# A change to a kernel

A Trainium2 kernel in Tile for eight cores. Each change is traced through the code before it is run; then its result is given, and at the end why.

## The inputs

From the reference program:

~~~python
D_MODEL = 1024
BATCH = 1
SEQ = 256
DEPTH = 2
N_MIXERS = 2
MOBA_HEADS = 16
MOBA_HEAD_DIM = D_MODEL // MOBA_HEADS
MOBA_BLOCK = 256
MOBA_TOPK = 3
MOBA_QCHUNK = 128
GMLP_EXPAND = 6
GMLP_DV = GMLP_EXPAND * D_MODEL // 2
GMLP_GROUPS = 8
GMLP_GROUP_DIM = GMLP_DV // GMLP_GROUPS
GMLP_CHUNK = 128
MOE_GROUPS = 8
MOE_EXPERTS_PER_GROUP = 8
MOE_EXPERTS = MOE_GROUPS * MOE_EXPERTS_PER_GROUP
MOE_TOPK = 2
MOE_D_EXPERT = D_MODEL // 4
MOE_ROW_BLOCK = 128
LN_EPS = 1e-5
DEEPNORM_ALPHA = (2.0 * DEPTH) ** 0.25
DEEPNORM_BETA = (8.0 * DEPTH) ** -0.25
N_MOBA_LAYERS = (DEPTH + 1) // 2
N_GMLP_LAYERS = DEPTH // 2
kernel_name = "hybrid_moba_gmlp_hmoe_deepnorm"
_drawn_inputs = setup_float32
def setup_float32(seed: int = 0) -> dict:
    key = jax.random.key(0)
    ks = jax.random.split(key, 24)
    D, E, F = D_MODEL, MOE_EXPERTS, MOE_D_EXPERT
    nrm = lambda k, shape, s: jax.random.normal(k, shape, jnp.float32) * s
    return {
        "x": nrm(ks[0], (BATCH, SEQ, D), 1.0),
        "moba_w_qkv": nrm(ks[1], (N_MOBA_LAYERS, D, 3 * D), D ** -0.5),
        "moba_w_o": nrm(ks[2], (N_MOBA_LAYERS, D, D), D ** -0.5 * DEEPNORM_BETA),
        "gmlp_w_in": nrm(ks[3], (N_GMLP_LAYERS, D, 2 * GMLP_DV), D ** -0.5),
        "gmlp_b_in": nrm(ks[4], (N_GMLP_LAYERS, 2 * GMLP_DV), 0.02),
        "gmlp_ln_g": 1.0 + nrm(ks[5], (N_GMLP_LAYERS, GMLP_DV), 0.02),
        "gmlp_ln_b": nrm(ks[6], (N_GMLP_LAYERS, GMLP_DV), 0.02),
        "gmlp_w_s": nrm(ks[7], (N_GMLP_LAYERS, GMLP_GROUPS, GMLP_CHUNK, GMLP_CHUNK), GMLP_CHUNK ** -0.5),
        "gmlp_b_s": 1.0 + nrm(ks[8], (N_GMLP_LAYERS, GMLP_GROUPS, GMLP_CHUNK), 0.02),
        "gmlp_w_out": nrm(ks[9], (N_GMLP_LAYERS, GMLP_DV, D), GMLP_DV ** -0.5 * DEEPNORM_BETA),
        "ln1_g": 1.0 + nrm(ks[10], (DEPTH, D), 0.02),
        "ln1_b": nrm(ks[11], (DEPTH, D), 0.02),
        "ln2_g": 1.0 + nrm(ks[12], (DEPTH, D), 0.02),
        "ln2_b": nrm(ks[13], (DEPTH, D), 0.02),
        "moe_w_grp": nrm(ks[14], (DEPTH, D, MOE_GROUPS), D ** -0.5),
        "moe_b_grp": nrm(ks[15], (DEPTH, MOE_GROUPS), 0.01),
        "moe_w_rt": nrm(ks[16], (DEPTH, D, E), D ** -0.5),
        "moe_b_rt": nrm(ks[17], (DEPTH, E), 0.01),
        "moe_w1": nrm(ks[18], (DEPTH, E, D, F), D ** -0.5),
        "moe_w3": nrm(ks[19], (DEPTH, E, D, F), D ** -0.5),
        "moe_w2": nrm(ks[20], (DEPTH, E, F, D), F ** -0.5 * DEEPNORM_BETA),
    }
def setup_float32(seed=0):
    import zlib
    import numpy as np
    out = dict(_drawn_inputs(seed))
    spreads = {}
    factors = {'gmlp_b_in': 7.782,
     'gmlp_ln_g': 38.866,
     'gmlp_ln_b': 37.2,
     'gmlp_b_s': 28.008,
     'moe_b_grp': 27.353,
     'moe_b_rt': 23.525}
    for name, (base, spread) in spreads.items():
        noise = np.random.default_rng([zlib.crc32(name.encode()), seed]).standard_normal(out[name].shape)
        drawn = base * np.exp(spread * noise) if base else spread * noise
        out[name] = __import__('jax').numpy.asarray(drawn.astype(out[name].dtype))
    for name, factor in factors.items():
        out[name] = (out[name] * factor).astype(out[name].dtype)
    return out
def setup_inputs():
    return {k: jnp.asarray(v).astype(jnp.bfloat16) for k, v in setup_float32(0).items()}
~~~

## The kernel

This version passes the check below. Lines that stand in the diff are not repeated here, as marked.

~~~python
import numpy as np
import ml_dtypes
import concourse.bass as bass
from concourse import mybir
BF = mybir.dt.bfloat16
F32 = mybir.dt.float32
AF = mybir.ActivationFunctionType
OP = mybir.AluOpType
# ... lines 9 to 15 stand in the diff
CORES = ("core_a", "core_b", "hbm")
def input_shard_spec():
    return {
        "moba_w_o": (None, CORES, None),
        "gmlp_ln_g": (None, CORES),
        "gmlp_ln_b": (None, CORES),
        "gmlp_w_s": (None, CORES, None, None),
        "gmlp_b_s": (None, CORES, None),
        "gmlp_w_out": (None, CORES, None),
        "moe_w1": (None, CORES, None, None),
        "moe_w3": (None, CORES, None, None),
        "moe_w2": (None, CORES, None, None),
    }
def kernel(tc, ins, outs):
    nc = tc.nc
    out = outs[0]
    MM = nc.tensor.matmul
    V = nc.vector
    A = nc.scalar
    i = np.arange(P)
    eye = (i[:, None] == i[None, :]).astype(np.float32)
    upper = (i[:, None] < i[None, :]).astype(np.float32)
    mask = np.where(i[None, :] <= i[:, None], 0.0, -1e30).astype(np.float32)
    tri = (i[None, :] <= i[:, None]).astype(np.float32)
    ones = np.ones((P, P), np.float32)
    qsel = np.zeros((P, P), np.float32)
    for q in range(4):
# ... lines 43 to 58 stand in the diff
        py = ctx.enter_context(tc.psum_pool(name="psY", bufs=1))
        ps = ctx.enter_context(tc.psum_pool(name="psS", bufs=2))
        def bank(dt=F32, n=512):
            return pp.tile([P, n if dt == F32 else 1024], dt, name="bk", tag="A")
        def small(dt=F32):
            return ps.tile([P, 512 if dt == F32 else 1024], dt, name="sm", tag="S")
        xn = sp.tile([P, 2, 1024], BF, name="xn", tag="xn")
        for h in range(2):
# ... lines 67 to 73 stand in the diff
        mask_c = cb[:, 256:384]
        tri_c = cb[:, 384:512]
        ones_c = cb[:, 512:640]
# ... lines 77 to 96 stand in the diff
        wr = cp.tile([P, 2, 8, 72], BF, name="wr")
        br = cp.tile([1, 2, 72], BF, name="br")
        for l in range(2):
            nc.gpsimd.dma_start(out=wr[:, l, :, 0:8], in_=ins["moe_w_grp"][l].rearrange("(k p) c -> p k c", p=P))
# ... lines 101 to 107 stand in the diff
        nc.gpsimd.dma_start(out=bu_row[:], in_=ins["gmlp_b_in"][:, bass.ds(pid_g * 384, 384)])
        lgb = cp.tile([2, 384], BF, name="lgb")
        nc.gpsimd.dma_start(out=lgb[0:1, :], in_=ins["gmlp_ln_g"][:, :])
        brow = cp.tile([2, 384], BF, name="brow")
        V.memset(brow[:], 1.0)
        nc.gpsimd.dma_start(out=brow[0:1, :], in_=ins["gmlp_ln_b"][:, :])
        w1row = cp.tile([2, 128], BF, name="w1row")
        nc.gpsimd.dma_start(out=w1row[1:2, :], in_=ins["gmlp_b_s"][0])
        wsn = cp.tile([P, 128], BF, name="wsn")
        nc.gpsimd.dma_start(out=wsn[:], in_=ins["gmlp_w_s"][0, 0])
        lnp = cp.tile([P, 8, 256], BF, name="lnp")
        for j in range(4):
# ... lines 120 to 131 stand in the diff
                cc.wait_inc(cc.sems[0], inc, acquire=[dst])
        def reduce_scatter(part, nm):
            rs = sp.tile([P, 8, 256], BF, name="rs_" + nm, tag="rs", bufs=1)
            exch(rs[:], part[:].rearrange("p h d -> p (h d)"), rearrange="R (S t) (g f) -> S (g t) R f", sizes=dict(g=8, t=16))
            acc = small()
            for r in range(8):
                MM(acc[:, 0:256], lhsT=ident, rhs=rs[:, r, :], start=(r == 0), stop=(r == 7))
            return acc
        def layer_norm(acc, xres, g, b, nm):
            xr = sp.tile([P, 256], F32, name="xr_" + nm, tag="xr", bufs=2)
            st = sp.tile([P, 2], F32, name="st_" + nm, tag="st", bufs=2)
            V.scalar_tensor_tensor(out=xr[:], in0=xres[:], scalar=ALPHA, in1=acc[:, 0:256], op0=OP.mult, op1=OP.add, accum_out=st[:, 0:1])
            junk = sp.tile([P, 256], F32, name="junk_" + nm, tag="junk", bufs=2)
            A.activation(out=junk[:], in_=xr[:], func=AF.Square, accum_out=st[:, 1:2])
            s = small()
            MM(s[:, 0:2], lhsT=blk_c, rhs=st[:], start=True, stop=True)
            mv = sp.tile([P, 4], F32, name="mv_" + nm, tag="mv", bufs=2)
            V.tensor_tensor(out=mv[:, 0:2], in0=s[:, 0:2], in1=epsv_c, op=OP.add)
            V.scalar_tensor_tensor(out=mv[:, 2:3], in0=mv[:, 0:1], scalar=mv[:, 0:1], in1=mv[:, 1:2], op0=OP.mult, op1=OP.subtract, reverse1=True)
            nc.gpsimd.tensor_tensor(out=mv[:, 3:4], in0=mv[:, 2:3], in1=half_c[:, 0:1], op=OP.pow)
            t = sp.tile([P, 256], F32, name="lt_" + nm, tag="lt", bufs=2)
            V.scalar_tensor_tensor(out=t[:], in0=xr[:], scalar=mv[:, 0:1], in1=g, op0=OP.subtract, op1=OP.mult)
            y = sp.tile([P, 256], BF, name="y_" + nm)
            V.scalar_tensor_tensor(out=y[:], in0=t[:], scalar=mv[:, 3:4], in1=b, op0=OP.mult, op1=OP.add)
            return y
        def own_T(y, nm):
            pt = small(BF)
            for fh in range(2):
                nc.tensor.transpose(pt[:, fh * 128:(fh + 1) * 128], y[:, fh * 128:(fh + 1) * 128], ident)
            yT = sp.tile([P, 2, 4, 2, 16], BF, name="yT_" + nm)
            for fh in range(2):
# ... lines 163 to 168 stand in the diff
        for g in range(4):
            b = bank(BF)
            for kk in range(2):
                k = g * 2 + kk
                for h in range(2):
                    nc.tensor.transpose(b[:, (kk * 2 + h) * 128:(kk * 2 + h + 1) * 128], xn[:, h, k * 128:(k + 1) * 128], ident)
            (V.tensor_copy if g % 2 == 0 else A.copy)(xT[:, 2 * g:2 * g + 2, :], b[:, 0:512].rearrange("p (k n) -> p k n", k=2))
        qk = sp.tile([P, 2, 256], BF, name="qk")
        b = bank()
        for s in range(2):
            for k in range(8):
                MM(b[:, s * 256:(s + 1) * 256], lhsT=wq[:, k, s, :], rhs=xT[:, k, :], start=(k == 0), stop=(k == 7))
        V.tensor_copy(qk[:], b[:].rearrange("p (s n) -> p s n", s=2))
        vv = sp.tile([P, 2, 128], BF, name="vv")
        b = bank()
        for h in range(2):
            for k in range(8):
                MM(b[:, h * 128:(h + 1) * 128], lhsT=xT[:, k, h * 128:(h + 1) * 128], rhs=wq[:, k, 2, :], start=(k == 0), stop=(k == 7))
        A.copy(vv[:], b[:, 0:256].rearrange("p (s n) -> p s n", s=2))
        sc = []
        mx = sp.tile([P, 4], F32, name="mx")
        sums = sp.tile([P, 4], F32, name="sums")
        for a in range(2):
            b = bank()
            sl = slice(a * 64, a * 64 + 64)
            MM(b[:, 0:128], lhsT=qk[sl, 0, 0:128], rhs=qk[sl, 1, 0:128], start=True, stop=False)
            MM(b[:, 0:128], lhsT=ident, rhs=mask_c, start=False, stop=True)
            MM(b[:, 128:384], lhsT=qk[sl, 0, 128:256], rhs=qk[sl, 1, 0:256], start=True, stop=False)
            MM(b[:, 256:384], lhsT=ident, rhs=mask_c, start=False, stop=True)
            V.tensor_reduce(out=mx[:, 2 * a:2 * a + 1], in_=b[:, 0:128], axis=AX.X, op=OP.max)
            V.tensor_reduce(out=mx[:, 2 * a + 1:2 * a + 2], in_=b[:, 128:384], axis=AX.X, op=OP.max)
            sc.append(b)
        nmx = sp.tile([P, 4], F32, name="nmx")
        V.tensor_scalar(out=nmx[:], in0=mx[:], scalar1=-0.125, scalar2=None, op0=OP.mult)
        pm = sp.tile([P, 2, 384], BF, name="pm")
        for a in range(2):
            for qi, cs in enumerate([slice(0, 128), slice(128, 384)]):
                c = 2 * a + qi
                A.activation(out=pm[:, a, cs], in_=sc[a][:, cs], func=AF.Exp, bias=nmx[:, c:c + 1], scale=0.125, accum_out=sums[:, c:c + 1])
        rin = sp.tile([P, 4], F32, name="rin")
        V.reciprocal(rin[:], sums[:])
        pTs = sp.tile([P, 2, 384], BF, name="pTs")
        for a in range(2):
            for qi, cs in enumerate([slice(0, 128), slice(128, 384)]):
                c = 2 * a + qi
                V.tensor_scalar(out=pm[:, a, cs], in0=pm[:, a, cs], scalar1=rin[:, c:c + 1], scalar2=None, op0=OP.mult)
            b = bank(BF)
            for j in range(3):
                nc.tensor.transpose(b[:, j * 128:(j + 1) * 128], pm[:, a, j * 128:(j + 1) * 128], ident)
            (V.tensor_copy if a == 0 else A.copy)(pTs[:, a, :], b[:, 0:384])
        ob = bank()
        for a in range(2):
            vs = slice(a * 64, a * 64 + 64)
            MM(ob[vs, 0:128], lhsT=vv[:, 0, vs], rhs=pTs[:, a, 0:128], start=True, stop=True)
            MM(ob[vs, 128:256], lhsT=vv[:, 0, vs], rhs=pTs[:, a, 128:256], start=True, stop=False)
            MM(ob[vs, 128:256], lhsT=vv[:, 1, vs], rhs=pTs[:, a, 256:384], start=False, stop=True)
        oT = sp.tile([P, 256], BF, name="oT")
        V.tensor_copy(oT[:], ob[:, 0:256])
        part = sp.tile([P, 2, 1024], BF, name="part0", tag="part", bufs=2)
        for h in range(2):
            for c in range(2):
                b = bank()
                MM(b[:], lhsT=oT[:, h * 128:(h + 1) * 128], rhs=wo[:, c * 512:(c + 1) * 512], start=True, stop=True)
                evac_part(part, h, c, b[:], h * 2 + c)
        acc = reduce_scatter(part, "a0")
        x1 = layer_norm(acc, xo, lnp[:, 0, :], lnp[:, 2, :], "l0a")
        def moe(l, y, weights):
            xg_n = sp.tile([P, 2, 1024], BF, name=f"xnat{l}", tag="xnat", bufs=1)
            exch(xg_n[:].rearrange("p h d -> p (h d)"), y[:], repeat="R (g t) f -> S (R t) (g f)", sizes=dict(g=8, t=16))
            yT = own_T(y, f"m{l}")
            lg = small()
            T = 32
            for k in range(8):
                MM(lg[0:T, 0:72], lhsT=yT[:, k % 2, (k // 2) * 32:(k // 2) * 32 + 32], rhs=wr[:, l, k, :], start=(k == 0), stop=False)
            MM(lg[0:T, 0:72], lhsT=ones_c[0:1, 0:T], rhs=br[:, l, :], start=False, stop=True)
            L = sp.tile([T, 72], F32, name=f"L{l}", tag="L")
            V.tensor_copy(L[:], lg[0:T, 0:72])
            r = sp.tile([T, 8], F32, name=f"r{l}", tag="r")
            V.tensor_reduce(out=r[:, 0:1], in_=L[:, 0:8], axis=AX.X, op=OP.max)
            V.tensor_scalar(out=r[:, 1:2], in0=r[:, 0:1], scalar1=-1.0, scalar2=None, op0=OP.mult)
            eg = sp.tile([T, 8], F32, name=f"eg{l}", tag="eg")
            A.activation(out=eg[:], in_=L[:, 0:8], func=AF.Exp, bias=r[:, 1:2], accum_out=r[:, 2:3])
            oh = sp.tile([T, 8], F32, name=f"oh{l}", tag="oh")
            V.tensor_scalar(out=oh[:], in0=L[:, 0:8], scalar1=r[:, 0:1], scalar2=None, op0=OP.is_equal)
            sel = sp.tile([T, 8, 8], F32, name=f"sel{l}", tag="sel")
            V.tensor_tensor(out=sel[:], in0=L[:, 8:72].rearrange("p (g e) -> p e g", g=8), in1=oh[:].unsqueeze(1).broadcast_to([T, 8, 8]), op=OP.mult)
            el = sp.tile([T, 8], F32, name=f"el{l}", tag="el")
            V.tensor_reduce(out=el[:], in_=sel[:], axis=AX.X, op=OP.add)
            t8 = sp.tile([T, 8], F32, name=f"t8{l}", tag="t8")
            V.max(out=t8[:], in_=el[:])
# ... lines 259 to 345 stand in the diff
        nc.tensor.transpose(b[:, 0:128], wsm[:], ident)
        wsT = cp.tile([P, 128], BF, name="wsT")
        V.tensor_copy(wsT[:], b[:, 0:128])
        b = small()
        MM(b[0:1, 0:128], lhsT=ones_c[:, 0:1], rhs=wsT[:], start=True, stop=True)
        w1f = cp.tile([1, 128], F32, name="w1f")
        V.tensor_copy(w1f[:], b[0:1, 0:128])
        w1hi = cp.tile([1, 128], BF, name="w1hi")
        V.tensor_copy(w1hi[:], w1f[:])
        w1lo = cp.tile([1, 128], BF, name="w1lo")
        V.tensor_tensor(out=w1lo[:], in0=w1f[:], in1=w1hi[:], op=OP.subtract)
        bsr = cp.tile([1, 128], BF, name="bsr")
        nc.gpsimd.dma_start(out=bsr[:], in_=ins["gmlp_b_s"][0])
        bias = cp.tile([P, 3, 128], F32, name="bias")
        b = bank()
        for kt in range(3):
            ks = slice(kt * 128, kt * 128 + 128)
            MM(b[:, ks], lhsT=brow[0:1, ks], rhs=w1hi[:], start=True, stop=False)
            MM(b[:, ks], lhsT=brow[0:1, ks], rhs=w1lo[:], start=False, stop=False)
            MM(b[:, ks], lhsT=ones_c[0:1, :], rhs=bsr[:], start=False, stop=True)
        V.tensor_copy(bias[:], b[:, 0:384].rearrange("p (k t) -> p k t", k=3))
        gcol = cp.tile([P, 6], F32, name="gcol")
        b = small()
        for kt in range(3):
            ks = slice(kt * 128, kt * 128 + 128)
# ... lines 371 to 376 stand in the diff
        x2v = sp.tile([P, 2, 2, 4, 8, 16], BF, name="x2v")
        for h in range(2):
            for fh in range(2):
                V.tensor_copy(x2v[:, h, fh], x2T[:, :, fh, :].rearrange("p r (q h t) -> p h q r t", q=4, h=2)[:, h])
        vg = sp.tile([P, 2, 384], F32, name="vg")
        vst = sp.tile([P, 2, 2], F32, name="vst")
        vj = sp.tile([P, 384], F32, name="vj")
        for h in range(2):
            b = bank()
            for k in range(8):
                MM(b[:, 0:384], lhsT=x2v[:, h, k % 2, k // 2].rearrange("p r t -> p (r t)"), rhs=win[:, k, 384:768], start=(k == 0), stop=False)
            MM(b[:, 0:384], lhsT=ones_c[0:1, :], rhs=bin_row[:], start=False, stop=True)
            A.activation(out=vg[:, h, :], in_=b[:, 0:384], func=AF.Gelu, accum_out=vst[:, h, 0:1])
            V.scalar_tensor_tensor(out=vj[:], in0=vg[:, h, :], scalar=1.0, in1=vg[:, h, :], op0=OP.mult, op1=OP.mult, accum_out=vst[:, h, 1:2])
        vall = sp.tile([P, 8, 4], F32, name="vall")
        exch(vall[:], vst[:].rearrange("p h s -> p (h s)"), repeat="R p f -> S p R f")
        uT = sp.tile([P, 3, 256], BF, name="guT")
        for kt in range(3):
            b = bank()
            for k in range(8):
                rv = x2T[:, :, k % 2, (k // 2) * 32:(k // 2) * 32 + 32].rearrange("p r (h t) -> p h r t", h=2)
                MM(b[:, 0:256], lhsT=win[:, k, kt * 128:(kt + 1) * 128], rhs=rv, start=(k == 0), stop=(k == 7))
            A.activation(out=uT[:, kt, :], in_=b[:, 0:256], func=AF.Gelu, bias=gcol[:, 3 + kt:4 + kt])
        vs = sp.tile([P, 4], F32, name="vs")
        V.tensor_reduce(out=vs[:], in_=vall[:].rearrange("p r f -> p f r"), axis=AX.X, op=OP.add)
        vm = sp.tile([P, 2, 4], F32, name="vm")
        V.tensor_scalar(out=vm[:, :, 0:2], in0=vs[:].rearrange("p (h s) -> p h s", h=2), scalar1=1.0 / 3072, scalar2=None, op0=OP.mult)
        V.tensor_tensor(out=vm[:, :, 2:3], in0=vm[:, :, 0:1], in1=vm[:, :, 0:1], op=OP.mult)
        V.scalar_tensor_tensor(out=vm[:, :, 2:3], in0=vm[:, :, 1:2], scalar=EPS, in1=vm[:, :, 2:3], op0=OP.add, op1=OP.subtract)
        nc.gpsimd.tensor_tensor(out=vm[:, :, 3:4], in0=vm[:, :, 2:3], in1=half_c.unsqueeze(2), op=OP.pow)
        vc = sp.tile([P, 2, 384], BF, name="vc")
        for h in range(2):
            V.tensor_scalar(out=vc[:, h, :], in0=vg[:, h, :], scalar1=vm[:, h, 0:1], scalar2=vm[:, h, 3:4], op0=OP.subtract, op1=OP.mult)
        um = sp.tile([P, 3, 256], BF, name="um")
        for kt in range(3):
            b = bank()
            for h in range(2):
                MM(b[:, h * 128:(h + 1) * 128], lhsT=vc[:, h, kt * 128:(kt + 1) * 128], rhs=wsT[:], start=True, stop=True)
            tm = rp.tile([P, 2, 128], F32, name="tm", tag="tm")
            V.scalar_tensor_tensor(out=tm[:], in0=b[:, 0:256].rearrange("p (h t) -> p h t", h=2), scalar=gcol[:, kt:kt + 1], in1=bias[:, kt, :].unsqueeze(1).broadcast_to([P, 2, 128]), op0=OP.mult, op1=OP.add)
            V.tensor_tensor(out=um[:, kt, :].rearrange("p (h t) -> p h t", h=2), in0=tm[:], in1=uT[:, kt, :].rearrange("p (h t) -> p h t", h=2), op=OP.mult)
        part = sp.tile([P, 2, 1024], BF, name="partg", tag="part", bufs=2)
        for h in range(2):
            for c in range(2):
                b = bank()
                for kt in range(3):
                    MM(b[:], lhsT=um[:, kt, h * 128:(h + 1) * 128], rhs=wout[:, kt, c * 512:(c + 1) * 512], start=(kt == 0), stop=(kt == 2))
                evac_part(part, h, c, b[:], h * 2 + c)
        acc = reduce_scatter(part, "g")
        x3 = layer_norm(acc, x2, lnp[:, 1, :], lnp[:, 3, :], "l1a")
        x4 = moe(1, x3, w_l1)
        z = sp.tile([P, 2, 1024], BF, name="z", tag="xn")
        exch(z[:].rearrange("p h d -> p (h d)"), x4[:], repeat="R (g t) f -> S (R t) (g f)", sizes=dict(g=8, t=16))
        for h in range(2):
            nc.sync.dma_start(out=out[0, h * 128:(h + 1) * 128, :], in_=z[:, h, :])
~~~

## The check

Each version is built for the chip and then run in the instruction-level simulator with its race detector on. The run must end, and the outputs must be finite and agree with the reference within bounds. A version can fail by a data race, a semaphore race, a deadlock, NaN or inf, wrong values, a read of memory that it has not written, or a refusal by the build. The simulator fills memory that was never written with NaN and refuses most reads of bytes that still belong to an earlier tile. Tile gives a tile its slot at its first write; tiles of one tag take their slots in the order in which the code first writes them, while other ready work may be reordered; a deadlock over slots is found when the kernel is built.

## Change 1, to the kernel above

~~~diff
--- before.py
+++ after.py
@@ -9,7 +9,8 @@
 AX = mybir.AxisListType
 P = 128
 D = 1024
-C = 128
+CE = 32
+KOUT = 3
 G8 = [list(range(8))]
 ALPHA = float((2.0 * 2) ** 0.25)
 EPS = 1e-5
@@ -43,16 +44,17 @@
         qsel[q, (i // 16) % 4 == q] = 1.0
     cb_np = np.concatenate([eye, upper, mask, tri, ones, -512.0 * eye, qsel], axis=1).astype(ml_dtypes.bfloat16)
     blk = ((i[:, None] % 16 == i[None, :] % 16) & (i[:, None] // 64 == i[None, :] // 64)).astype(np.float32) / 1024.0
-    iota = np.broadcast_to(np.arange(P, dtype=np.float32)[None, :] - 512.0, (P, P))
-    extra = np.broadcast_to(np.array([0.0, EPS, -0.5, -0.5], np.float32)[None, :], (P, 4))
+    iota = np.broadcast_to(np.arange(CE, dtype=np.float32)[None, :] - 512.0, (P, CE))
+    extra = np.broadcast_to(np.array([0.0, EPS, -0.5, -0.5] + [CE * m + 0.5 for m in range(1, 8)], np.float32)[None, :], (P, 11))
     cf_np = np.concatenate([blk, iota, extra], axis=1).astype(np.float32)
     cb_d = nc.inline_tensor(cb_np, name="cb_const")
     cf_d = nc.inline_tensor(cf_np, name="cf_const")
     pid = nc.sync.partition_id()
+    pid_g = nc.gpsimd.partition_id()
     from contextlib import ExitStack
     with ExitStack() as ctx:
         cp = ctx.enter_context(tc.sbuf_pool(name="const", bufs=1))
-        wp = ctx.enter_context(tc.sbuf_pool(name="wexp", bufs=7))
+        wp = ctx.enter_context(tc.sbuf_pool(name="wexp", bufs=11))
         sp = ctx.enter_context(tc.sbuf_pool(name="work", bufs=1))
         rp = ctx.enter_context(tc.sbuf_pool(name="rot", bufs=2))
         pp = ctx.enter_context(tc.psum_pool(name="psA", bufs=4))
@@ -67,7 +69,7 @@
             nc.sync.dma_start(out=xn[:, h, :], in_=ins["x"][0, h * 128:(h + 1) * 128, :])
         cb = cp.tile([P, 7 * P], BF, name="cb")
         nc.scalar.dma_start(out=cb[:], in_=cb_d[:, :])
-        cf = cp.tile([P, 2 * P + 4], F32, name="cf")
+        cf = cp.tile([P, P + CE + 11], F32, name="cf")
         nc.scalar.dma_start(out=cf[:], in_=cf_d[:, :])
         ident = cb[:, 0:128]
         upper_c = cb[:, 128:256]
@@ -77,20 +79,22 @@
         m512_c = cb[:, 640:768]
         qsel_c = cb[:, 768:896]
         blk_c = cf[:, 0:128]
-        iota_c = cf[:, 128:256]
-        epsv_c = cf[:, 256:258]
-        half_c = cf[:, 258:260]
-        wq = sp.tile([P, 8, 3, 128], BF, name="wq")
+        iota_c = cf[:, P:P + CE]
+        epsv_c = cf[:, P + CE:P + CE + 2]
+        half_c = cf[:, P + CE + 2:P + CE + 4]
+        lims_c = cf[:, P + CE + 4:P + CE + 11]
+        wst = wp.tile([P, 6144], BF, name="wst", tag="w")
+        wq = wst[:, 0:3072].rearrange("p (k s c) -> p k s c", k=8, s=3)
+        wo = wst[:, 3072:4096]
         for s in range(3):
             src = ins["moba_w_qkv"][0].rearrange("(k p) c -> p k c", p=P)
             nc.sync.dma_start(out=wq[:, :, s, :], in_=src[:, :, bass.ds(pid * 128 + s * 1024, 128)])
-        wo = sp.tile([P, 1024], BF, name="wo")
-        nc.sync.dma_start(out=wo[:], in_=ins["moba_w_o"][0])
+        nc.sync.dma_start(out=wo, in_=ins["moba_w_o"][0])
         xo = sp.tile([P, 256], BF, name="xo")
         for q in range(4):
             for h in range(2):
                 src = ins["x"][0, h * 128:(h + 1) * 128, q * 256:(q + 1) * 256]
-                nc.sync.dma_start(out=xo[h * 64 + q * 16:h * 64 + q * 16 + 16, :], in_=src[bass.ds(pid * 16, 16), :])
+                nc.gpsimd.dma_start(out=xo[h * 64 + q * 16:h * 64 + q * 16 + 16, :], in_=src[bass.ds(pid_g * 16, 16), :])
         prm = cp.tile([4, 8, 256], BF, name="prm")
         for j, nm in enumerate(["ln1_g", "ln1_b", "ln2_g", "ln2_b"]):
             nc.gpsimd.dma_start(out=prm[:, 2 * j:2 * j + 2, :], in_=ins[nm].rearrange("l (q f) -> q l f", q=4))
@@ -101,7 +105,6 @@
             nc.gpsimd.dma_start(out=wr[:, l, :, 8:72], in_=ins["moe_w_rt"][l].rearrange("(k p) c -> p k c", p=P))
         nc.gpsimd.dma_start(out=br[:, :, 0:8], in_=ins["moe_b_grp"][:, :].unsqueeze(0))
         nc.gpsimd.dma_start(out=br[:, :, 8:72], in_=ins["moe_b_rt"][:, :].unsqueeze(0))
-        pid_g = nc.gpsimd.partition_id()
         bin_row = cp.tile([1, 384], BF, name="bin_row")
         nc.gpsimd.dma_start(out=bin_row[:], in_=ins["gmlp_b_in"][:, bass.ds(pid_g * 384 + 3072, 384)])
         bu_row = cp.tile([1, 384], BF, name="bu_row")
@@ -120,12 +123,26 @@
             b = bank()
             MM(b[:], lhsT=qsel_c[0:4, :], rhs=prm[:, 2 * j:2 * j + 2, :], start=True, stop=True)
             A.copy(lnp[:, 2 * j:2 * j + 2, :], b[:].rearrange("p (a f) -> p a f", a=2))
+        wdmas = []
+        def wdma(dst, src):
+            d = nc.sync.dma_start(out=dst, in_=src)
+            if len(wdmas) >= KOUT:
+                tc.add_manual_dep(d.ins, wdmas[-KOUT].ins.name, mybir.DependencyInfo(mybir.DependencyClass.Sync, mybir.DependencyReason.DATA), reason="weight queue depth")
+            wdmas.append(d)
         def load_expert(l, e):
             w = wp.tile([P, 3, 2048], BF, name="wexp", tag="w")
-            nc.sync.dma_start(out=w[:, 0, :], in_=ins["moe_w1"][l, e].rearrange("(p k) f -> p (k f)", p=P))
-            nc.sync.dma_start(out=w[:, 1, :], in_=ins["moe_w3"][l, e].rearrange("(p k) f -> p (k f)", p=P))
-            nc.sync.dma_start(out=w[:, 2, :], in_=ins["moe_w2"][l, e].rearrange("(p k) f -> p (k f)", p=P))
+            for j, nm in enumerate(["moe_w1", "moe_w3", "moe_w2"]):
+                wdma(w[:, j, :], ins[nm][l, e].rearrange("(p k) f -> p (k f)", p=P))
             return w
+        w_l0 = [load_expert(0, e) for e in range(8)]
+        win = wp.tile([P, 8, 768], BF, name="win", tag="w")
+        wsrc = ins["gmlp_w_in"][0].rearrange("(k p) c -> p k c", p=P)
+        wdma(win[:, :, 0:384], wsrc[:, :, bass.ds(pid * 384, 384)])
+        wdma(win[:, :, 384:768], wsrc[:, :, bass.ds(pid * 384 + 3072, 384)])
+        wou = wp.tile([P, 6144], BF, name="wou", tag="w")
+        wout = wou[:, 0:3072].rearrange("p (k c) -> p k c", k=3)
+        wdma(wout, ins["gmlp_w_out"][0].rearrange("(k p) c -> p k c", p=P))
+        w_l1 = [load_expert(1, 0)]
         def exch(dst, src, **kw):
             with tc.collective(replica_groups=G8, shared_outs=[dst], sems=1) as cc:
                 inc = cc.remote_dma_broadcast_einops(dst, src, remote_sem=cc.sems[0], **kw)
@@ -163,6 +180,9 @@
                 V.tensor_copy(yT[:, fh], pt[:, fh * 128:(fh + 1) * 128].rearrange("p (h q t) -> p q h t", h=2, q=4))
             yT = yT[:].rearrange("p a q h t -> p a (q h t)")
             return yT
+        def warm(func, src):
+            d = rp.tile([1, 1], F32, name="warm", tag="warm")
+            A.activation(out=d[:], in_=src, func=func)
         def evac_part(part, h, c, src, k):
             (V.tensor_copy if k % 2 == 0 else A.copy)(part[:, h, c * 512:(c + 1) * 512], src)
         xT = sp.tile([P, 8, 256], BF, name="xT", tag="xT")
@@ -259,87 +279,103 @@
             V.tensor_scalar(out=r[:, 3:4], in0=t8[:, 0:1], scalar1=-1.0, scalar2=None, op0=OP.mult)
             ee = sp.tile([T, 8], F32, name=f"ee{l}", tag="ee")
             A.activation(out=ee[:], in_=el[:], func=AF.Exp, bias=r[:, 3:4])
-            gt = sp.tile([T, 9], F32, name=f"gt{l}", tag="gt")
-            V.scalar_tensor_tensor(out=gt[:, 1:9], in0=el[:], scalar=t8[:, 1:2], in1=ee[:], op0=OP.is_ge, op1=OP.mult, accum_out=r[:, 4:5])
+            gt = sp.tile([T, 8], F32, name=f"gt{l}", tag="gt")
+            V.scalar_tensor_tensor(out=gt[:], in0=el[:], scalar=t8[:, 1:2], in1=ee[:], op0=OP.is_ge, op1=OP.mult, accum_out=r[:, 4:5])
             V.tensor_tensor(out=r[:, 5:6], in0=r[:, 4:5], in1=r[:, 2:3], op=OP.mult)
             V.reciprocal(r[:, 6:7], r[:, 5:6])
-            V.tensor_scalar(out=gt[:, 1:9], in0=gt[:, 1:9], scalar1=r[:, 6:7], scalar2=None, op0=OP.mult)
-            V.memset(gt[:, 0:1], 1.0)
-            gs = sp.tile([T, 8, 9], BF, name=f"gs{l}", tag="gs")
-            V.tensor_tensor(out=gs[:], in0=oh[:].unsqueeze(2).broadcast_to([T, 8, 9]), in1=gt[:].unsqueeze(1).broadcast_to([T, 8, 9]), op=OP.mult)
-            Mx = sp.tile([P, 2, 9], BF, name=f"Mx{l}", tag="Mx")
+            gs = sp.tile([T, 8, 8], BF, name=f"gs{l}", tag="gs")
+            V.scalar_tensor_tensor(out=gs[:], in0=oh[:].unsqueeze(2).broadcast_to([T, 8, 8]), scalar=r[:, 6:7], in1=gt[:].unsqueeze(1).broadcast_to([T, 8, 8]), op0=OP.mult, op1=OP.mult)
+            warm(AF.Silu, ee[0:1, 0:1])
+            Mx = sp.tile([P, 2, 8], BF, name=f"Mx{l}", tag="Mx")
             exch(Mx[:].rearrange("p h c -> p (h c)"), gs[:], rearrange="R (h t) S c -> S (R t) (h c)", sizes=dict(h=2, t=16))
+            mk = sp.tile([P, 2, 8], BF, name=f"mk{l}", tag="mk")
+            V.tensor_scalar(out=mk[:], in0=Mx[:], scalar1=0.0, scalar2=None, op0=OP.is_gt)
             pos = small()
-            MM(pos[:, 0:2], lhsT=upper_c, rhs=Mx[:, :, 0], start=True, stop=False)
-            MM(pos[:, 0:2], lhsT=m512_c, rhs=Mx[:, :, 0], start=False, stop=False)
-            MM(pos[:, 1:2], lhsT=ones_c, rhs=Mx[:, 0, 0:1], start=False, stop=True)
-            posb = sp.tile([P, 2], F32, name=f"pos{l}", tag="posb")
-            V.tensor_copy(posb[:], pos[:, 0:2])
-            Sel = sp.tile([P, 2, C], BF, name=f"Sel{l}", tag="Sel")
-            for h in range(2):
-                V.tensor_scalar(out=Sel[:, h, :], in0=iota_c, scalar1=posb[:, h:h + 1], scalar2=None, op0=OP.is_equal)
-            xgT = sp.tile([P, 8, C], BF, name=f"xgT{l}", tag="xgT")
+            MM(pos[:, 0:16], lhsT=upper_c, rhs=mk[:].rearrange("p h e -> p (h e)"), start=True, stop=False)
+            MM(pos[:, 0:16], lhsT=m512_c, rhs=mk[:].rearrange("p h e -> p (h e)"), start=False, stop=False)
+            MM(pos[:, 8:16], lhsT=ones_c, rhs=mk[:, 0, :], start=False, stop=True)
+            MM(pos[:, 16:24], lhsT=ones_c, rhs=mk[:, 0, :], start=True, stop=False)
+            MM(pos[:, 16:24], lhsT=ones_c, rhs=mk[:, 1, :], start=False, stop=True)
+            posb = sp.tile([P, 2, 8], F32, name=f"pos{l}", tag="posb")
+            V.tensor_copy(posb[:], pos[:, 0:16].rearrange("p (h e) -> p h e", h=2))
+            cmax = sp.tile([P, 2], F32, name=f"cmax{l}", tag="cmax")
+            V.tensor_reduce(out=cmax[:, 0:1], in_=pos[:, 16:24], axis=AX.X, op=OP.max)
+            over = sp.tile([P, 8], F32, name=f"over{l}", tag="over")
+            V.tensor_scalar(out=over[:, 0:7], in0=lims_c, scalar1=cmax[:, 0:1], scalar2=None, op0=OP.is_lt, op1=OP.add, accum_out=cmax[:, 1:2])
+            nx = sp.tile([P, 1], mybir.dt.int32, name=f"nx{l}", tag="nx")
+            V.tensor_copy(nx[:], cmax[:, 1:2])
+            part = sp.tile([P, 2, 1024], BF, name=f"partm{l}", tag="part", bufs=2)
             xv = xg_n[:].rearrange("p h (j k) -> p h k j", k=8)
-            for kb in range(2):
-                b = bank()
-                for k4 in range(4):
+            def moe_pass(extra):
+                if extra:
+                    V.tensor_scalar(out=posb[:], in0=posb[:], scalar1=-float(CE), scalar2=None, op0=OP.add)
+                Sel = sp.tile([P, 2, 8, CE], BF, name="Sel", tag="Sel")
+                for h in range(2):
+                    V.tensor_tensor(out=Sel[:, h], in0=iota_c.unsqueeze(1).broadcast_to([P, 8, CE]), in1=posb[:, h, :].unsqueeze(2).broadcast_to([P, 8, CE]), op=OP.is_equal)
+                SelG = sp.tile([P, 2, 8, CE], BF, name="SelG", tag="SelG")
+                nc.gpsimd.tensor_tensor(out=SelG[:], in0=Sel[:], in1=Mx[:].unsqueeze(3).broadcast_to([P, 2, 8, CE]), op=OP.mult)
+                xgT = sp.tile([P, 8, 256], BF, name="xgT", tag="xgT")
+                for kb in range(4):
+                    b = bank()
+                    for k2 in range(2):
+                        for h in range(2):
+                            MM(b[:, k2 * 256:(k2 + 1) * 256], lhsT=xv[:, h, kb * 2 + k2], rhs=Sel[:, h].rearrange("p e j -> p (e j)"), start=(h == 0), stop=(h == 1))
+                    (V.tensor_copy if kb % 2 == 0 else A.copy)(xgT[:, kb * 2:kb * 2 + 2, :], b[:].rearrange("p (k c) -> p k c", k=2))
+                SelT = sp.tile([P, 2, 2, 128], BF, name="SelT", tag="SelT")
+                ysb = sp.tile([P, 2, 1024], BF, name="ysb", tag="ysb")
+                for hf in range(2):
+                    hb = small()
+                    for k in range(8):
+                        for e in range(4):
+                            w = weights[hf * 4 + e]
+                            MM(hb[e * 32:(e + 1) * 32, :], lhsT=xgT[:, k, hf * 128 + e * 32:hf * 128 + e * 32 + 32], rhs=w[:, 0:2, k * 256:(k + 1) * 256], start=(k == 0), stop=(k == 7), tile_position=(0, e * 32))
+                    sg = rp.tile([P, 256], BF, name="sg", tag="sg")
+                    A.activation(out=sg[:], in_=hb[:, 0:256], func=AF.Silu)
+                    if l == 0 and hf == 1 and not extra:
+                        last_silu.append(sg)
+                    u = rp.tile([P, 256], BF, name="u", tag="u")
+                    V.tensor_tensor(out=u[:], in0=sg[:], in1=hb[:, 256:512], op=OP.mult)
+                    tb = small(BF)
+                    for fh in range(2):
+                        nc.tensor.transpose(tb[:, fh * 128:(fh + 1) * 128], u[:, fh * 128:(fh + 1) * 128], ident)
+                    uT = rp.tile([P, 2, 128], BF, name="uT", tag="uT")
+                    V.tensor_copy(uT[:], tb[:, 0:256].rearrange("p (f s) -> p f s", f=2))
+                    Y = py.tile([P, 1024], F32, name="Y", tag="Y")
+                    for c in range(2):
+                        for fh in range(2):
+                            for e in range(4):
+                                w2 = weights[hf * 4 + e][:, 2, :].rearrange("p (two n) -> p two n", two=2)
+                                MM(Y[e * 32:(e + 1) * 32, c * 512:(c + 1) * 512], lhsT=uT[:, fh, e * 32:(e + 1) * 32], rhs=w2[:, fh, c * 512:(c + 1) * 512], start=(fh == 0), stop=(fh == 1), tile_position=(0, e * 32))
+                    V.tensor_copy(ysb[:, hf, 0:512], Y[:, 0:512])
+                    A.copy(ysb[:, hf, 512:1024], Y[:, 512:1024])
+                    sT = small(BF)
                     for h in range(2):
-                        MM(b[:, k4 * C:(k4 + 1) * C], lhsT=xv[:, h, kb * 4 + k4], rhs=Sel[:, h, :], start=(h == 0), stop=(h == 1))
-                (V.tensor_copy if kb == 0 else A.copy)(xgT[:, kb * 4:kb * 4 + 4, :], b[:].rearrange("p (k c) -> p k c", k=4))
-            gb = sp.tile([P, 8, C], BF, name=f"gb{l}", tag="gb")
-            for kb in range(2):
-                b = bank()
-                for k4 in range(4):
+                        nc.tensor.transpose(sT[:, h * 128:(h + 1) * 128], SelG[:, h, hf * 4:hf * 4 + 4, :].rearrange("p e j -> p (e j)"), ident)
+                    V.tensor_copy(SelT[:, hf], sT[:, 0:256].rearrange("p (h n) -> p h n", h=2))
+                banks = {}
+                for hf in range(2):
                     for h in range(2):
-                        e = kb * 4 + k4
-                        MM(b[:, k4 * C:(k4 + 1) * C], lhsT=Mx[:, h, 1 + e:2 + e].broadcast_to([P, P]), rhs=Sel[:, h, :], start=(h == 0), stop=(h == 1))
-                (V.tensor_copy if kb == 0 else A.copy)(gb[:, kb * 4:kb * 4 + 4, :], b[:].rearrange("p (k c) -> p k c", k=4))
-            sT = small(BF)
-            for h in range(2):
-                nc.tensor.transpose(sT[:, h * 128:(h + 1) * 128], Sel[:, h, :], ident)
-            SelT = sp.tile([P, 2, 128], BF, name=f"SelT{l}", tag="SelT")
-            V.tensor_copy(SelT[:], sT[:, 0:256].rearrange("p (h n) -> p h n", h=2))
-            Y = py.tile([P, 1024], F32, name=f"Y{l}", tag="Y")
-            for e in range(8):
-                w = weights[e]
-                w1v = w[:, 0, :].rearrange("p (k f two) -> p k two f", k=8, two=2)
-                w3v = w[:, 1, :].rearrange("p (k f two) -> p k two f", k=8, two=2)
-                w2v = w[:, 2, :].rearrange("p (two n) -> p two n", two=2)
-                hb = bank()
-                for j, wv in enumerate([w1v, w3v]):
-                    for fh in range(2):
-                        o = (j * 2 + fh) * C
-                        for k in range(8):
-                            MM(hb[:, o:o + C], lhsT=wv[:, k, fh, :], rhs=xgT[:, k, :], start=(k == 0), stop=(k == 7))
-                sg = rp.tile([P, 2, C], BF, name="sg", tag="sg")
-                A.activation(out=sg[:], in_=hb[:, 0:2 * C].rearrange("p (a c) -> p a c", a=2), func=AF.Silu)
-                u1 = rp.tile([P, 2, C], BF, name="u1", tag="u1")
-                V.tensor_tensor(out=u1[:], in0=sg[:], in1=hb[:, 2 * C:4 * C].rearrange("p (a c) -> p a c", a=2), op=OP.mult)
-                uT = rp.tile([P, 2, C], BF, name="uT", tag="uT")
-                V.tensor_tensor(out=uT[:], in0=u1[:], in1=gb[:, e, :].unsqueeze(1).broadcast_to([P, 2, C]), op=OP.mult)
-                for c in range(2):
-                    for fh in range(2):
-                        MM(Y[:, c * 512:(c + 1) * 512], lhsT=uT[:, fh, :], rhs=w2v[:, fh, c * 512:(c + 1) * 512], start=(e == 0 and fh == 0), stop=(e == 7 and fh == 1))
-            ysb = sp.tile([P, 1024], BF, name=f"ysb{l}", tag="ysb")
-            V.tensor_copy(ysb[:, 0:512], Y[:, 0:512])
-            A.copy(ysb[:, 512:1024], Y[:, 512:1024])
-            part = sp.tile([P, 2, 1024], BF, name=f"partm{l}", tag="part", bufs=2)
-            for h in range(2):
-                for c in range(2):
-                    b = bank()
-                    MM(b[:], lhsT=SelT[:, h, :], rhs=ysb[:, c * 512:(c + 1) * 512], start=True, stop=True)
-                    evac_part(part, h, c, b[:], h * 2 + c)
+                        for c in range(2):
+                            if hf == 0:
+                                banks[h, c] = bank()
+                            MM(banks[h, c][:], lhsT=SelT[:, hf, h, :], rhs=ysb[:, hf, c * 512:(c + 1) * 512], start=(hf == 0), stop=(hf == 1))
+                for h in range(2):
+                    for c in range(2):
+                        if extra:
+                            pv = part[:, h, c * 512:(c + 1) * 512]
+                            V.tensor_tensor(out=pv, in0=pv, in1=banks[h, c][:], op=OP.add)
+                        else:
+                            evac_part(part, h, c, banks[h, c][:], h * 2 + c)
+            moe_pass(False)
+            nr = nc.values_load(nx[0:1, 0:1], min_val=0, max_val=7)
+            with tc.If(nr > 0):
+                with tc.For_i(0, nr, 1):
+                    moe_pass(True)
             acc = reduce_scatter(part, f"m{l}")
             return layer_norm(acc, y, lnp[:, 4 + l, :], lnp[:, 6 + l, :], f"l{l}m")
-        w_l0 = [load_expert(0, e) for e in range(8)]
+        last_silu = []
         x2 = moe(0, x1, w_l0)
-        win = sp.tile([P, 8, 768], BF, name="win")
-        wsrc = ins["gmlp_w_in"][0].rearrange("(k p) c -> p k c", p=P)
-        nc.sync.dma_start(out=win[:, :, 0:384], in_=wsrc[:, :, bass.ds(pid * 384, 384)])
-        nc.sync.dma_start(out=win[:, :, 384:768], in_=wsrc[:, :, bass.ds(pid * 384 + 3072, 384)])
-        wout = sp.tile([P, 3, 1024], BF, name="wout")
-        nc.sync.dma_start(out=wout[:], in_=ins["gmlp_w_out"][0].rearrange("(k p) c -> p k c", p=P))
-        w_l1 = [load_expert(1, e) for e in range(8)]
+        warm(AF.Gelu, last_silu[0][0:1, 0:1])
         wsm = cp.tile([P, 128], BF, name="wsm")
         V.tensor_tensor(out=wsm[:], in0=wsn[:], in1=tri_c, op=OP.mult)
         b = small(BF)
@@ -371,6 +407,7 @@
             MM(b[:, kt:kt + 1], lhsT=lgb[0:1, ks], rhs=ones_c[0:1, 0:1], start=True, stop=True)
             MM(b[:, 3 + kt:4 + kt], lhsT=bu_row[:, ks], rhs=ones_c[0:1, 0:1], start=True, stop=True)
         V.tensor_copy(gcol[:], b[:, 0:6])
+        w_l1 += [load_expert(1, e) for e in range(1, 8)]
         x2oT = own_T(x2, "g")
         x2T = sp.tile([P, 8, 2, 128], BF, name="x2T", tag="xT")
         exch(x2T[:].rearrange("p r a m -> p r (a m)"), x2oT.rearrange("p a m -> p (a m)"), repeat="R p f -> S p R f")
~~~

### Trace

1. The diff, hunk by hunk.
- Constants: `C` goes; `CE = 32` and `KOUT = 3` arrive.
- `cf` becomes 128+32+11 columns; `iota_c`, `epsv_c`, `half_c` move and `lims_c` is new. Pool `wexp` goes from 7 to 11 buffers.
- `wq` and `wo` become views of `wst`, tag "w". The `xo` loads move to the gpsimd queue with `pid_g`.
- `wdma` adds manual dependencies. `w_l0`, `win`, `wou` and `w_l1[0]` are loaded early, all with tag "w".
- `warm` is added.
- `moe` is rewritten: one selection of 32 slots per expert, `moe_pass`, and a run-time `If`/`For_i` for overflow.
- A Gelu warm-up is added, and the other seven `w_l1` loads come after `gcol`.

2. Constants. Columns run 0:128 blk, 128:160 iota, 160:162 (0, EPS), 162:164 (-0.5, -0.5), 164:171 the limits 32m+0.5. The array `extra` has 4+7 = 11 columns and the tile 171. Every slice of `cf` matches.

3. Weight slots. Is there a cycle? A "w" tile is 6144 bf16, 12288 B. First writes: `wst`, eight `w_l0`, `win`, `wou`, which is 11 slots. The twelfth, `w_l1[0]`, needs `wst` released, after the QKV and output projections. Those read `xT`, `wq` and `wo`; the `wq` and `wo` loads stand on the sync queue ahead of the waiting DMA. Nothing they need stands behind it. `w_l1[1..7]` take the slots of `w_l0[0..6]`, free after the MoE of layer 0. The dependency `wdmas[-KOUT]` always points to an earlier DMA. No cycle shows.

4. Space. Four more slots cost 49152 B. Removed: `wq` 6144, `wo` 2048, `win` 12288, `wout` 6144, and `gb` 2048. Net growth is near 20 KiB before the small tiles. The total cannot be formed, because lines are left out.

5. PSUM. Four banks in `pp`, two for `Y`, two in `ps`: 8. In the combine, `banks` holds four `bank()` tiles at once, exactly the pool; the gather's banks have been evacuated by then. Per `hf`, `hb`, `tb` and `sT` rotate over two slots, each with a reader before the next need.

6. Accumulation flags. `hb[e*32:(e+1)*32, :]` opens four groups in one bank, interleaved over k. Does one start clear another? The Trainium skill's PSUM page puts the zero region at bank × written quadrants; M = 32 at partitions 0, 32, 64, 96 is one quadrant each, so every group keeps its bits. `Y` is the same per 512-column bank. In `pos`, the group on 0:16 ends before the start on 16:24, and the cleared bits are not accumulated on again.

7. Positions. `upper` counts earlier selected tokens, `m512_c` subtracts 512 for a selected one, and `ones_c` adds the first half's count to the second. A selected token gets rank-512, which `iota_c` matches for ranks 0 to 31. An unselected one has a position of at least 0, and after seven subtractions of 32 at least -224; it never reaches -512..-481. With `cmax` = 40 the `is_lt` sum is 1, so one extra pass runs; at 32 it is 0, at 33 it is 1. All 256 tokens give 7, the declared maximum.

8. Rotation of `sg`. The tile kept in `last_silu` is read by `warm(AF.Gelu, ...)`, written after the loop. Can the loop starve? Two slots: the kept tile holds one until `warm` has read it. That `warm` needs nothing from the loop, and other ready work may be reordered, so no certain cycle follows.

9. Gather and first product. `xv` takes token columns d = j*8 + k, giving `xgT[j, k, slot]`. The load `"(p k) f -> p (k f)"` puts row p*8+k of w1 at partition p, columns k*256 onward. With `w[:, 0:2, k*256:(k+1)*256]` the rhs is 2×256 = 512 columns, and contraction indices agree. So `hb[slot, f]` is hidden unit f of w1, and column 256+f of w3, in natural order.

10. Second product. Which hidden unit meets which w2 row? `u[slot, f]` keeps f in natural order. The transpose takes `u[:, fh * 128:(fh + 1) * 128]`, so `uT[q, fh, slot]` is hidden unit fh*128 + q. The w2 load uses the same `"(p k) f -> p (k f)"` with 256 rows, p = 128, hence k = 2: partition p holds rows 2p and 2p+1. The view `rearrange("p (two n) -> p two n", two=2)` makes `w2[q, fh, :]` row 2q + fh.
 First trip, fh = 0, q = 0: unit 0 with row 0, right. q = 1: unit 1 with row 2. Middle, q = 64: unit 64 with row 128. Last, q = 127: unit 127 with row 254. For fh = 1, q = 0: unit 128 with row 1; q = 127: unit 255 with row 255.
 Equality needs fh*128 + q = 2q + fh, which holds only for units 0 and 255.

11. Does any line undo it? The removed code had `w1v = ...rearrange("p (k f two) -> p k two f", k=8, two=2)`, which picked hidden columns 2f + fh for each half and so matched rows 2p + fh. The new rhs takes contiguous columns, `sg`, `u` and `uT` are plain copies in order, and `load_expert` treats w2 as before. Nothing permutes. 254 of 256 hidden units in every expert meet another unit's w2 row.

12. Size of the error. The output of each MoE expert becomes a finite sum of the usual scale, essentially uncorrelated with the right one. It enters `layer_norm` beside ALPHA times the residual (about 1.41) in both layers. With w2 scaled by 0.5 and gates from a group probability, the MoE term is perhaps a tenth of the residual, so the output moves by several per cent of its spread twice, and layer 1's routing can flip as well. That is far above bf16 rounding; the check's bound is not printed.

13. Remaining places. `SelG` on GpSimd reads only SBUF, `Sel` and `Mx`. The gate is now applied through `SelT` from `SelG` in the combine, which is equivalent by linearity. `gs` scales with `r[:, 6:7]` as the former two steps did. In extra passes `part` is read after the first pass wrote it, within tracked tiles. Both `moe` calls run this path.

14. Weighing. No race, cycle, or unwritten read follows from the printed lines; the build's view of the run-time loop is the remaining uncertainty. The w2 row mismatch is certain on every schedule and yields finite numbers, so the forecast is that the run ends and the comparison fails.

Verdict before the run: it gives wrong values (chance of passing: 6 in 100).

### Result

The version was refused by the build.

~~~text
ValueError: Not enough space for pool "work" with 64.5625 kb per partition, max_allocated=0 in MemoryType.SB. There was 56.09375 kb per partition left
Pool allocated at kernel.py:58
~~~

## Trying a fix

Pool "work" asks for 64.5625 KiB and 56.09375 are left after "const" and "wexp". The printed tiles of "work", padded to 32 bytes, sum to 66112 B, the first number. `bufs=11` set it off: eleven 12288 B slots take 132 KiB. Pool "rot", not yet placed, needs another 5184 B, so the shortfall is 13.53 KiB and one slot's 12 are not enough. Ten slots, with `x2v` in the idle slot of `xn`, free 16. `wou` then takes the slot of `wst`, and the eight layer 1 experts load after layer 0's MoE, so no early load waits on the loop. Step 10's hidden-row mismatch also stands: `u` must be transposed with step 2 to match the w2 rows 2q + fh.

~~~diff
--- before.py
+++ after.py
@@ -55,5 +55,5 @@
     with ExitStack() as ctx:
         cp = ctx.enter_context(tc.sbuf_pool(name="const", bufs=1))
-        wp = ctx.enter_context(tc.sbuf_pool(name="wexp", bufs=11))
+        wp = ctx.enter_context(tc.sbuf_pool(name="wexp", bufs=10))
         sp = ctx.enter_context(tc.sbuf_pool(name="work", bufs=1))
         rp = ctx.enter_context(tc.sbuf_pool(name="rot", bufs=2))
@@ -143,5 +143,4 @@
         wout = wou[:, 0:3072].rearrange("p (k c) -> p k c", k=3)
         wdma(wout, ins["gmlp_w_out"][0].rearrange("(k p) c -> p k c", p=P))
-        w_l1 = [load_expert(1, 0)]
         def exch(dst, src, **kw):
             with tc.collective(replica_groups=G8, shared_outs=[dst], sems=1) as cc:
@@ -338,5 +337,5 @@
                     tb = small(BF)
                     for fh in range(2):
-                        nc.tensor.transpose(tb[:, fh * 128:(fh + 1) * 128], u[:, fh * 128:(fh + 1) * 128], ident)
+                        nc.tensor.transpose(tb[:, fh * 128:(fh + 1) * 128], u[:].rearrange("p (f two) -> p two f", two=2)[:, fh, :], ident)
                     uT = rp.tile([P, 2, 128], BF, name="uT", tag="uT")
                     V.tensor_copy(uT[:], tb[:, 0:256].rearrange("p (f s) -> p f s", f=2))
@@ -408,9 +407,9 @@
             MM(b[:, 3 + kt:4 + kt], lhsT=bu_row[:, ks], rhs=ones_c[0:1, 0:1], start=True, stop=True)
         V.tensor_copy(gcol[:], b[:, 0:6])
-        w_l1 += [load_expert(1, e) for e in range(1, 8)]
+        w_l1 = [load_expert(1, e) for e in range(8)]
         x2oT = own_T(x2, "g")
         x2T = sp.tile([P, 8, 2, 128], BF, name="x2T", tag="xT")
         exch(x2T[:].rearrange("p r a m -> p r (a m)"), x2oT.rearrange("p a m -> p (a m)"), repeat="R p f -> S p R f")
-        x2v = sp.tile([P, 2, 2, 4, 8, 16], BF, name="x2v")
+        x2v = sp.tile([P, 2, 2, 4, 8, 16], BF, name="x2v", tag="xn")
         for h in range(2):
             for fh in range(2):
~~~

68.09 KiB are left for "work" at 60.5625 and "rot" at 5.0625, which leaves about 2.47. `xn`, `x2v` and `z` are 4096 B each and live one after another; `wou` waits only for the projections. The step-2 transpose makes unit 2q + fh meet its w2 row. The run-time loop, the `sg` tile kept across it and the column-tiled groups have not yet been run, so a second fault may show. Chance of passing: 66 in 100.

The patched version passed the check.

The run confirms that the patched version fits and passes; it was not run on a chip. The patch cures the fault, since ten slots and a shared tag reserve fewer bytes. It gives up the early load of `w_l1[0]`. The transpose hunk was not tested alone, so its need rests on the code. In the forecast, "`wou` waits only for the projections" is false: `wdmas[-KOUT]` also makes it wait for an earlier weight DMA.

## Why change 1 failed

The SBUF pools lie side by side in each partition, and each reserves, for each tag, that tag's buffers times its largest tile, summed over the tags, whether or not tiles of different tags live at once. The kernel before the change fitted because `bufs=7` held "wexp" to 84 KiB. Taking `wq`, `wo`, `win`, `wout` and `gb` out of "work" gave back 28 KiB against the 48 KiB that four more slots cost.

On a chip. The build refuses this version, so no program exists and nothing reaches a chip.

The trace in hindsight. Step 4 went wrong: "The total cannot be formed, because lines are left out." The omitted lines stand in the diff, so every `sp` tile is printed. The Trainium skill's SBUF page gives about 208 KiB usable; less 132 KiB for "wexp" and 19.75 KiB for the printed `const` tiles, about 56.25 KiB remains, within 0.16 KiB of the message, and "work" needs clearly more. The step's growth of 20 KiB also left out 6 KiB: `SelG` is new, and `xgT`, `ysb`, `Sel` and `SelT` double.

Step 14 then called only the build's view of the run-time loop uncertain, though step 4 had left the space open too. Its forecast that the run ends and the comparison fails, and the verdict of wrong values, were false: the build refused the version.

Steps 10 and 11 hold by the code: contiguous hidden halves meet w2 rows 2q + fh. No run shows the wrong values, since the build stopped first and the patched version transposes `u` with step 2. Step 12's "perhaps a tenth" was an unsupported estimate.

To carry over. When a change adds buffers or tiles to an SBUF pool, add up every SBUF pool by tag in bytes, in the order of allocation and through the last pool, against about 208 KiB per partition, before tracing values.
